# A change to a kernel

A Trainium2 kernel in Tile for eight cores. Each change is traced through the code before it is run; then its result is given, and at the end why.

## The reference

~~~python
import jax, jax.numpy as jnp
from jax import lax
import numpy as np
D_MODEL = 1024
BATCH = 1
SEQ = 1024
DEPTH = 1
SB_HEADS = 8
SB_HEAD_DIM = 64
SB_WIDTH = SB_HEADS * SB_HEAD_DIM
SB_BLOCK = 128
GLA_HEADS = 4
GLA_DK = 64
GLA_DV = 128
GLA_KW = GLA_HEADS * GLA_DK
GLA_VW = GLA_HEADS * GLA_DV
GLA_RANK = 16
GLA_TAU = 16.0
GLA_CHUNK = 64
D_FF = 2816
CONV_WIDTH = 3
EPS = 1e-6
IN_SIZES = (SB_WIDTH, SB_WIDTH, SB_WIDTH,
            GLA_KW, GLA_KW, GLA_VW, GLA_VW,
            GLA_RANK,
            D_MODEL, D_MODEL)
IN_TOTAL = sum(IN_SIZES)
kernel_name = "hybrid_stickbreak_gla_convffn"
def rms_norm(x, g):
    xf = x.astype(jnp.float32)
    xf = xf * lax.rsqrt(jnp.mean(xf * xf, axis=-1, keepdims=True) + EPS)
    return xf.astype(x.dtype) * g
def to_heads(t, n_heads):
    b, s, _ = t.shape
    return t.reshape(b, s, n_heads, -1).transpose(0, 2, 1, 3)
def from_heads(t):
    b, h, s, d = t.shape
    return t.transpose(0, 2, 1, 3).reshape(b, s, h * d)
def stick_breaking_attention(q, k, v):
    s_len, dh = q.shape[2], q.shape[3]
    scale = dh ** -0.5
    outs = []
    for i0 in range(0, s_len, SB_BLOCK):
        end = i0 + SB_BLOCK
        qb = q[:, :, i0:end]
        kb = k[:, :, :end]
        vb = v[:, :, :end]
        z = jnp.einsum('bhqd,bhkd->bhqk', qb, kb).astype(jnp.float32) * scale
        t_idx = i0 + jnp.arange(SB_BLOCK)[:, None]
        s_idx = jnp.arange(end)[None, :]
        strict = s_idx < t_idx
        log_keep = jnp.where(strict, jax.nn.log_sigmoid(-z), 0.0)
        tail = lax.cumsum(log_keep, axis=3, reverse=True) - log_keep
        log_w = jax.nn.log_sigmoid(z) + tail
        w = jnp.where(strict, jnp.exp(log_w), 0.0)
        outs.append(jnp.einsum('bhqk,bhkd->bhqd', w.astype(v.dtype), vb))
    return jnp.concatenate(outs, axis=2)
def gla_chunked(q, k, v, log_a):
    b, h, s_len, dk = q.shape
    dv = v.shape[-1]
    c = GLA_CHUNK
    n = s_len // c
    qf = q.astype(jnp.float32).reshape(b, h, n, c, dk)
    kf = k.astype(jnp.float32).reshape(b, h, n, c, dk)
    vf = v.astype(jnp.float32).reshape(b, h, n, c, dv)
    cum = jnp.cumsum(log_a.reshape(b, h, n, c, dk), axis=3)
    cum_last = cum[:, :, :, -1:]
    q_dec = qf * jnp.exp(cum)
    k_inv = kf * jnp.exp(-cum)
    k_to_end = kf * jnp.exp(cum_last - cum)
    att = jnp.einsum('bhnck,bhnsk->bhncs', q_dec, k_inv)
    causal = jnp.tril(jnp.ones((c, c), dtype=bool))
    att = jnp.where(causal, att, 0.0)
    o_intra = jnp.einsum('bhncs,bhnsv->bhncv', att, vf)
    d_state = jnp.einsum('bhnck,bhncv->bhnkv', k_to_end, vf)
    chunk_decay = jnp.exp(cum_last[:, :, :, 0])
    def step(state, inp):
        dec, ds = inp
        return dec[..., None] * state + ds, state
    init = jnp.zeros((b, h, dk, dv), jnp.float32)
    _, states_before = lax.scan(step, init,
                                (jnp.moveaxis(chunk_decay, 2, 0), jnp.moveaxis(d_state, 2, 0)))
    states_before = jnp.moveaxis(states_before, 0, 2)
    o_inter = jnp.einsum('bhnck,bhnkv->bhncv', q_dec, states_before)
    return (o_intra + o_inter).reshape(b, h, s_len, dv)
def mixing_sublayer(xn, w_in, b_gate, w_alpha_up, b_alpha, gla_norm_g,
                    w_branch_sb, w_branch_gla, w_out):
    proj = xn @ w_in
    offsets = np.cumsum(IN_SIZES)[:-1].tolist()
    (sb_q, sb_k, sb_v, g_q, g_k, g_v, g_r, g_a,
     gate_sb, gate_gla) = jnp.split(proj, offsets, axis=-1)
    o_sb = stick_breaking_attention(to_heads(sb_q, SB_HEADS),
                                    to_heads(sb_k, SB_HEADS),
                                    to_heads(sb_v, SB_HEADS))
    o_sb = from_heads(o_sb)
    a_pre = (g_a @ w_alpha_up + b_alpha).astype(jnp.float32)
    log_a = jax.nn.log_sigmoid(a_pre) / GLA_TAU
    o_gla = gla_chunked(to_heads(g_q, GLA_HEADS) * (GLA_DK ** -0.5),
                        to_heads(g_k, GLA_HEADS),
                        to_heads(g_v, GLA_HEADS),
                        to_heads(log_a, GLA_HEADS))
    o_gla = o_gla * lax.rsqrt(jnp.mean(o_gla * o_gla, axis=-1, keepdims=True) + EPS)
    o_gla = from_heads(o_gla).astype(xn.dtype) * gla_norm_g * jax.nn.silu(g_r)
    y = (jax.nn.sigmoid(gate_sb + b_gate[0]) * (o_sb @ w_branch_sb)
         + jax.nn.sigmoid(gate_gla + b_gate[1]) * (o_gla @ w_branch_gla))
    return y @ w_out
def causal_depthwise_conv(u, w, bias):
    k_w = w.shape[0]
    s_len = u.shape[1]
    up = jnp.pad(u, ((0, 0), (k_w - 1, 0), (0, 0)))
    out = bias
    for i in range(k_w):
        out = out + up[:, i:i + s_len] * w[i]
    return out
def conv_ffn(hn, w_ffn_in, conv_w, conv_b, w_ffn_out):
    u = hn @ w_ffn_in
    a, g = jnp.split(u, 2, axis=-1)
    a = causal_depthwise_conv(a, conv_w, conv_b)
    return (jax.nn.gelu(a) * g) @ w_ffn_out
def setup_float32(seed: int = 0) -> dict:
    key = jax.random.key(0)
    ks = jax.random.split(key, 16)
    f32 = jnp.float32
    def nrm(k, shape, scale):
        return jax.random.normal(k, shape, f32) * scale
    return {
        "x": jax.random.normal(ks[0], (BATCH, SEQ, D_MODEL), f32),
        "norm_mix_g": 1.0 + nrm(ks[1], (DEPTH, D_MODEL), 0.02),
        "w_in": nrm(ks[2], (DEPTH, D_MODEL, IN_TOTAL), D_MODEL ** -0.5),
        "b_gate": nrm(ks[3], (DEPTH, 2, D_MODEL), 0.02),
        "w_alpha_up": nrm(ks[4], (DEPTH, GLA_RANK, GLA_KW), GLA_RANK ** -0.5),
        "b_alpha": nrm(ks[5], (DEPTH, GLA_KW), 0.1),
        "gla_norm_g": 1.0 + nrm(ks[6], (DEPTH, GLA_VW), 0.02),
        "w_branch_sb": nrm(ks[7], (DEPTH, SB_WIDTH, D_MODEL), SB_WIDTH ** -0.5),
        "w_branch_gla": nrm(ks[8], (DEPTH, GLA_VW, D_MODEL), GLA_VW ** -0.5),
        "w_out": nrm(ks[9], (DEPTH, D_MODEL, D_MODEL), D_MODEL ** -0.5),
        "norm_ffn_g": 1.0 + nrm(ks[10], (DEPTH, D_MODEL), 0.02),
        "w_ffn_in": nrm(ks[11], (DEPTH, D_MODEL, 2 * D_FF), D_MODEL ** -0.5),
        "conv_w": nrm(ks[12], (DEPTH, CONV_WIDTH, D_FF), CONV_WIDTH ** -0.5),
        "conv_b": nrm(ks[13], (DEPTH, D_FF), 0.01),
        "w_ffn_out": nrm(ks[14], (DEPTH, D_FF, D_MODEL), D_FF ** -0.5),
        "norm_final_g": 1.0 + nrm(ks[15], (D_MODEL,), 0.02),
    }
def reference_float32(x, norm_mix_g, w_in, b_gate, w_alpha_up, b_alpha, gla_norm_g,
              w_branch_sb, w_branch_gla, w_out, norm_ffn_g, w_ffn_in, conv_w,
              conv_b, w_ffn_out, norm_final_g):
    h = x
    for i in range(DEPTH):
        xn = rms_norm(h, norm_mix_g[i])
        h = h + mixing_sublayer(xn, w_in[i], b_gate[i], w_alpha_up[i], b_alpha[i],
                                gla_norm_g[i], w_branch_sb[i], w_branch_gla[i], w_out[i])
        hn = rms_norm(h, norm_ffn_g[i])
        h = h + conv_ffn(hn, w_ffn_in[i], conv_w[i], conv_b[i], w_ffn_out[i])
    return rms_norm(h, norm_final_g)
_drawn_inputs = setup_float32
def setup_float32(seed=0):
    import zlib
    import numpy as np
    out = dict(_drawn_inputs(seed))
    spreads = {}
    factors = {'norm_mix_g': 3.195,
     'b_gate': 8.0,
     'b_alpha': 3.611,
     'gla_norm_g': 8.0,
     'norm_ffn_g': 11.425,
     'conv_b': 31.669,
     'norm_final_g': 8.188}
    for name, (base, spread) in spreads.items():
        noise = np.random.default_rng([zlib.crc32(name.encode()), seed]).standard_normal(out[name].shape)
        drawn = base * np.exp(spread * noise) if base else spread * noise
        out[name] = __import__('jax').numpy.asarray(drawn.astype(out[name].dtype))
    for name, factor in factors.items():
        out[name] = (out[name] * factor).astype(out[name].dtype)
    return out
def setup_inputs():
    return {k: jnp.asarray(v).astype(jnp.bfloat16) for k, v in setup_float32(0).items()}
def reference(**inputs):
    out = reference_float32(**{k: v.astype(jnp.float32) for k, v in inputs.items()})
    return jax.tree.map(lambda v: v.astype(jnp.bfloat16), out)
~~~

## The kernel

This version passes the check below. Parts that the changes do not touch are left out, as marked.

~~~python
import numpy as np
import ml_dtypes
from concourse import bass, mybir
from concourse.libnrt import PhysicalAddress, get_dma_mask_from_physical, logical_to_physical_core_id
BF = mybir.dt.bfloat16
F16 = mybir.dt.float16
F32 = mybir.dt.float32
I32 = mybir.dt.int32
U16 = mybir.dt.uint16
ACTF = mybir.ActivationFunctionType
ALU = mybir.AluOpType
PSUM = bass.MemoryType.PSUM
P = 128
D = 1024
H = 512
EPS = 1e-6
CORES8 = ("core_a", "core_b", "hbm")
GROUPS = [list(range(8))]
FF = 352
JW = (128, 128, 96)
NEG = -30000.0
def input_shard_spec():
    return {
        "w_alpha_up": (None, None, ("core_a", "core_b")),
        "b_alpha": (None, ("core_a", "core_b")),
        "conv_w": (None, None, CORES8),
        "conv_b": (None, CORES8),
        "gla_norm_g": (None, CORES8),
    }
def _consts():
    s = np.arange(P)[:, None]
    t = np.arange(P)[None, :]
    t6 = np.arange(64)[None, :]
    same = (s // 64) == (t // 64)
    bf = np.concatenate(
# ... lines 36 to 54 left out
def kernel(tc, ins, outs):
    nc = tc.nc
    pe, act, dve, pool, sp = nc.tensor, nc.scalar, nc.vector, nc.gpsimd, nc.sync
    out = outs[0]
    w_in = ins["w_in"]
    bf_np, f16_np, f32_np = _consts()
    cbf_d = nc.inline_tensor(bf_np, name="cbf")
    cf16_d = nc.inline_tensor(f16_np, name="cf16")
    cf32_d = nc.inline_tensor(f32_np, name="cf32")
    def dep(i2, i1, sync):
        kind = mybir.DependencyClass.Sync if sync else mybir.DependencyClass.NoSync
        tc.add_manual_dep(
            i2.ins, i1.ins.name,
            mybir.DependencyInfo(kind, mybir.DependencyReason.DATA),
            reason="order",
        )
    with (
        tc.tile_pool(name="const", bufs=1) as cp,
        tc.tile_pool(name="wts", bufs=1) as wp,
        tc.tile_pool(name="acts", bufs=1) as ap,
        tc.tile_pool(name="work", bufs=1) as kp,
        tc.tile_pool(name="ps", bufs=6, space=PSUM) as pp,
        tc.tile_pool(name="psacc", bufs=1, space=PSUM) as pacc,
    ):
        def bank(dt=F32):
            return pp.tile([P, 512 if dt == F32 else 1024], dt, name="bank", tag="bank")
        def accb():
            return [pacc.tile([P, H], F32, name=f"acc{i}", tag=f"acc{i}") for i in range(2)]
        xnT = [ap.tile([P, 8, 8, 64], BF, name=f"xnT{h}") for h in range(2)]
        rxS = [ap.tile([64, 8, 64], BF, name=f"rxS{h}") for h in range(2)]
        rxG = ap.tile([P, 8, 2, 64], BF, name="rxG")
        gate = [ap.tile([P, 8, 2, 64], F16, name=f"gate{h}") for h in range(2)]
        hnT = xnT
        mR = [[ap.tile([P, 8, 64], BF, name=f"mR{h}{j}") for j in range(3)] for h in range(2)]
        gat = [t[:].rearrange("p r k t -> p r (k t)") for t in xnT]
        shared = [t[:] for t in (*xnT, *rxS, rxG, *gate, *mR[0], *mR[1])]
        NSEM = 19
        col_cm = tc.collective(replica_groups=GROUPS, shared_outs=shared, sems=NSEM)
        cc = col_cm.__enter__()
        E = mybir.EngineType
        man = tc.manual_schedule(engines={E.PE, E.Activation, E.DVE, E.Pool, E.SP})
        man.__enter__()
        sem_i = [0]
        def bcast(dst, src, full, **kw):
            s = cc.sems[sem_i[0]]
            sem_i[0] += 1
            inc = cc.remote_dma_broadcast_einops(dst, src, remote_sem=s, **kw)
            trig = cc.last_trigger
            cc.wait_inc(s, inc, acquire=[full])
            return trig
        x_t = [ap.tile([P, H], BF, name=f"x_t{h}") for h in range(2)]
        pid = sp.partition_id()
        c64 = sp.snap(pid * 64)
        for h in range(2):
            sp.dma_start(out=x_t[h][:], in_=ins["x"][0, bass.ds(c64 + h * 512, 64), :].rearrange("t (c f) -> c t f", c=2))
        def load_g(eng, src, nm):
            t = cp.tile([P, H], BF, name=nm)
            for ch in range(2):
                eng.dma_start(out=t[ch * 64:ch * 64 + 64, :], in_=src[:, ch * H:ch * H + H].to_broadcast([64, H]))
            return t
        pairm = cp.tile([P, P], F32, name="pairm")
        act.dma_start(out=pairm[:], in_=cf32_d[:, :])
        gmix = load_g(act, ins["norm_mix_g"][0:1, :], "gmix")
        cbf = cp.tile([P, 2 * P + 128], BF, name="cbf_s")
        act.dma_start(out=cbf[:], in_=cbf_d[:, :])
# ... lines 120 to 123 left out
        mhalf = cp.tile([P, 1], F32, name="mhalf")
        pool.memset(mhalf[:], -0.5)
        warm = cp.tile([P, 1], F32, name="warm")
        act.activation(warm[:], mhalf[:], ACTF.Softplus)
        w_a = wp.tile([P, 8, 320], BF, name="w_a", tag="w_a")
        w_sqk = wp.tile([P, 8, 128], BF, name="w_sqk")
        w_ga = wp.tile([P, 8, 16], BF, name="w_ga")
        w_gc = wp.tile([P, 8, 256], BF, name="w_gc")
        w_r = wp.tile([P, 8, 64], BF, name="w_r")
        def wcols(c, n):
            return w_in[0, :, bass.ds(c, n)].rearrange("(k p) c -> p k c", p=P)
        h64 = sp.snap((pid // 2) * 64)
        c128 = sp.snap(pid * 128)
        f352 = sp.snap(pid * FF)
        w_al = cp.tile([16, 64], BF, name="w_al")
        b_al = cp.tile([1, 64], BF, name="b_al")
        sp.dma_start(out=w_ga[:], in_=wcols(3072, 16))
        sp.dma_start(out=w_al[:], in_=ins["w_alpha_up"][0, :, :])
        sp.dma_start(out=b_al[:], in_=ins["b_alpha"][0:1, :])
        sp.dma_start(out=w_sqk[:, :, 0:64], in_=wcols(c64, 64))
        sp.dma_start(out=w_sqk[:, :, 64:128], in_=wcols(c64 + 512, 64))
        sp.dma_start(out=w_a[:, :, 64:128], in_=wcols(c64 + 1024, 64))
        sp.dma_start(out=w_a[:, :, 128:192], in_=wcols(c64 + 2048, 64))
        scr = [wp.tile([P, 8 * D], BF, name=f"scr{i}", tag=f"fo{i + 1}") for i in range(2)]
        scr_at = [0, 0]
        def carve(i, shape, dt):
            size = 4 if dt == F32 else 2
            n = 1
            for v in shape[1:]:
# ... lines 153 to 159 left out
            if len(shape) == 3:
                v = v.rearrange("p (a b) -> p a b", b=shape[2])
            return v
        epsb = cp.tile([P, 1], F32, name="epsb")
        pool.memset(epsb[:], EPS / 2)
        par_rows = [slice(0, 64), slice(64, 128)]
        G = slice(64, 128)
        def norm_steps(src, g, dst, cp_eng=None):
            junk = kp.tile([P, H], BF, name="junk")
            ss = kp.tile([P, 1], F32, name="ss", bufs=2)
            act.activation(junk[:], src, ACTF.Square, accum_out=ss[:])
            yield
            pm = bank()
            pe.matmul(pm[:, 0:1], pairm[:], ss[:], start=True, stop=True)
            a = kp.tile([P, 1], F32, name="ra", bufs=2)
            dve.tensor_scalar(a[:], pm[:, 0:1], 1.0 / D, EPS, ALU.mult, ALU.add)
            r = kp.tile([P, 1], F32, name="rr", bufs=2)
            pool.tensor_tensor(r[:], a[:], mhalf[:, 0:1], ALU.pow)
            yield
            tp = bank(BF)
            s2 = [kp.tile([P, 256], BF, name=f"nrm_s{q}", bufs=2) for q in range(2)]
            for q in range(2):
                cs = slice(q * 256, q * 256 + 256)
                dve.scalar_tensor_tensor(s2[q][:], src[:, cs], r[:], g[:, cs], ALU.mult, ALU.mult)
            for q in range(2):
                for j in range(2):
                    pe.transpose(tp[:, (2 * q + j) * P:(2 * q + j + 1) * P], s2[q][:, j * P:(j + 1) * P], ident)
            yield
            f = cp_eng or dve.tensor_copy
            tv = tp[:, 0:H].rearrange("p (j c t) -> p c j t", j=4, c=2)
            f(dst[:].rearrange("p (c j) t -> p c j t", c=2), tv)
        def run(g):
            for _ in g:
                pass
        xT = [ap.tile([P, 8, 64], BF, name=f"xT{h}") for h in range(2)]
        sq_j = kp.tile([P, H], BF, name="junk")
        x_ss = [kp.tile([P, 1], F32, name="ss", bufs=2) for _ in range(2)]
        x_pm = [bank() for _ in range(2)]
        x_a = [kp.tile([P, 1], F32, name="ra", bufs=2) for _ in range(2)]
        x_r = [kp.tile([P, 1], F32, name="rr", bufs=2) for _ in range(2)]
        x_s = [[kp.tile([P, 256], BF, name=f"nrm_s{q}", bufs=2) for q in range(2)] for _ in range(2)]
        for h in range(2):
            act.activation(sq_j[:], x_t[h][:], ACTF.Square, accum_out=x_ss[h][:])
            pe.matmul(x_pm[h][:, 0:1], pairm[:], x_ss[h][:], start=True, stop=True)
        def x_rstd(h):
            dve.tensor_scalar(x_a[h][:], x_pm[h][:, 0:1], 1.0 / D, EPS, ALU.mult, ALU.add)
            pool.tensor_tensor(x_r[h][:], x_a[h][:], mhalf[:, 0:1], ALU.pow)
        def x_scale(h):
            for q in range(2):
                cs = slice(q * 256, q * 256 + 256)
                dve.scalar_tensor_tensor(x_s[h][q][:], x_t[h][:, cs], x_r[h][:], gmix[:, cs], ALU.mult, ALU.mult)
        def x_trans(h):
            tp = bank(BF)
            for q in range(2):
                for j in range(2):
                    pe.transpose(tp[:, (2 * q + j) * P:(2 * q + j + 1) * P], x_s[h][q][:, j * P:(j + 1) * P], ident)
            tv = tp[:, 0:H].rearrange("p (j c t) -> p c j t", j=4, c=2)
            dve.tensor_copy(xT[h][:].rearrange("p (c j) t -> p c j t", c=2)[:, :, 0:2, :], tv[:, :, 0:2, :])
            return dve.tensor_copy(xT[h][:].rearrange("p (c j) t -> p c j t", c=2)[:, :, 2:4, :], tv[:, :, 2:4, :])
        x_rstd(0)
        x_scale(0)
        x_rstd(1)
        trig_x = []
        wb = bank()
        def warm_up(n):
            for _ in range(n):
                pe.matmul(wb[:, 0:384], ident, cbf[:], start=True, stop=True)
        gaw = carve(0, [16, 8, P], BF)
        for h in range(2):
            if h:
                x_scale(1)
            xc = x_trans(h)
            if h == 0:
                dep(sp.dma_start(out=w_a[:, :, 192:256], in_=wcols(h64 + 1792, 64)), xc, True)
                gap = bank(BF)
                for k in range(8):
                    pe.transpose(gap[0:16, k * P:(k + 1) * P], w_ga[:, k, :], ident)
                act.copy(gaw.rearrange("p k c -> p (k c)"), gap[0:16, :])
            else:
                alp = bank()
                for k in range(8):
                    pe.matmul(alp[:, k * 64:(k + 1) * 64], gaw[:, k, :], w_al[:], start=True, stop=True)
                act.copy(w_a[:, :, 0:64], alp[:].rearrange("p (k c) -> p k c", k=8))
            warm_up(2 if h == 0 else 5)
            trig_x.append(bcast(xnT[h][:], xT[h][:], xnT[h][:], repeat="R p k t -> S p R k t"))
        bulk = []
        depth = [3]
        def load(out_, in_, after=None):
            d = sp.dma_start(out=out_, in_=in_)
            dep(d, after or (bulk[-depth[0]] if len(bulk) >= 3 else trig_x[1]), True)
            if after is None:
                bulk.append(d)
        load(w_a[:, :, 256:320], wcols(h64 + 1536, 64), trig_x[1])
        cf16 = cp.tile([P, 4 * P], F16, name="cf16_s")
        load(cf16[:], cf16_d[:, :], trig_x[0])
        ntri = cf16[:, 0:P]
        nones = cf16[:, P:2 * P]
        triu = cf16[:, 2 * P:3 * P]
        tris = cf16[:, 3 * P:4 * P]
        bg = cp.tile([P, 2], BF, name="bg")
        load(bg[:], ins["b_gate"][0, :, bass.ds(c128, 128)].rearrange("g p -> p g"), trig_x[0])
        gng = cp.tile([P, 1], BF, name="gng")
        load(gng[64:128, :], ins["gla_norm_g"][0:1, :].rearrange("o p -> p o"), trig_x[0])
        load(w_gc[:, :, 0:128], wcols(c128 + 3088, 128), trig_x[1])
        load(w_gc[:, :, 128:256], wcols(c128 + 4112, 128), trig_x[1])
        load(w_r[:], wcols(c64 + 2560, 64), trig_x[1])
        w_br = wp.tile([P, 2, 4, D], BF, name="w_br")
        w_o = wp.tile([P, 8, D], BF, name="w_o")
        w_f = wp.tile([P, 8, 2 * FF], BF, name="w_f")
        w_fo = [wp.tile([P, 8, D], BF, name="w_fo0")]
        kp_ = lambda src: src.rearrange("(k p) c -> p k c", p=P)
        for br, nm in ((0, "w_branch_sb"), (1, "w_branch_gla")):
            for q in range(4):
                load(w_br[:, br, q:q + 1, :], kp_(ins[nm][0, q * P:(q + 1) * P, :]))
        cwb = cp.tile([P, 3, 4], BF, name="cwb")
        for j, w in enumerate(JW):
            load(cwb[0:w, j, 0:3], ins["conv_w"][0, :, j * P:j * P + w].rearrange("i p -> p i"), bulk[0])
            load(cwb[0:w, j, 3:4], ins["conv_b"][0:1, j * P:j * P + w].rearrange("o p -> p o"), bulk[0])
        gffn = load_g(sp, ins["norm_ffn_g"][0:1, :], "gffn")
        gfin = load_g(sp, ins["norm_final_g"][None, :], "gfin")
        for k in range(8):
            load(w_o[:, k:k + 1, :], kp_(ins["w_out"][0, k * P:(k + 1) * P, :]))
        def load_wf(after):
            n = len(bulk)
            for c0, src0, w in ((0, 0, FF), (FF, 2816 + 320, 32), (FF + 32, 2816, 320)):
                for k in range(0, 8, 4):
                    load(w_f[:, k:k + 4, c0:c0 + w], kp_(ins["w_ffn_in"][0, k * P:(k + 4) * P, bass.ds(f352 + src0, w)]))
                    if len(bulk) == n + 1:
                        dep(bulk[-1], after, True)
        wfo_v = ins["w_ffn_out"][0, :, :].rearrange("(r q) c -> q r c", r=8)
        def load_fo(j, after=None):
            w = JW[j]
            depth[0] = 2
            for r in range(8):
                load(w_fo[j][0:w, r:r + 1, :], wfo_v[j * P:j * P + w, r:r + 1, :])
                if after is not None and r < 2:
                    dep(bulk[-1], after, True)
        qk = ap.tile([P, D], BF, name="qk")
        kq = ap.tile([P, D], BF, name="kq")
        gqp = carve(1, [P, 8, 64], BF)
        scq = cp.tile([P, 1], F32, name="scq")
        pool.memset(scq[0:64, :], 0.125)
        pool.memset(scq[64:128, :], 1.0)
        tok = ap.tile([P, 8, 192], BF, name="tok")
        lsp = carve(1, [P, H], F16)
        sv = lambda i: tok[:, i, 0:64]
        def tok_proj(h):
            for b in range(2):
                pt = bank()
                for i in (2 * b, 2 * b + 1):
                    c = (i % 2) * 256
                    for k in range(8):
                        for e in range(2):
                            pe.matmul(
                                pt[64 * e:64 * e + 64, c:c + 256],
                                xnT[h][:, 2 * i + e, k, :], w_a[:, k, 0:256],
                                start=(k == 0), stop=False, skip_group_check=True,
                            )
                    for e in range(2):
                        pe.matmul(pt[64 * e:64 * e + 64, c:c + 64], onesb[0:1, :], b_al[:], start=False, stop=True, skip_group_check=True)
                i0 = 4 * h + 2 * b
                pv = pt[:].rearrange("p (i c) -> p i c", i=2)
                act.activation(lsp[:, i0 * 64:i0 * 64 + 128].rearrange("p (i c) -> p i c", i=2), pv[:, :, 0:64], ACTF.Softplus, scale=-1.0)
                dve.tensor_copy(tok[:, i0:i0 + 2, :], pv[:, :, 64:256])
                yield
        def qk_proj(h):
            ps = bank()
            for k in range(8):
                pe.matmul(ps[:], w_sqk[:, k, :], xnT[h][:, :, k, :], start=(k == 0), stop=(k == 7))
                if k == 3:
                    yield
            c = slice(h * H, h * H + H)
            act.activation(qk[:, c], ps[:], ACTF.Identity, scale=scq[:])
            dve.tensor_copy(kq[64:128, c], qk[0:64, c])
            dve.tensor_copy(kq[0:64, c], qk[64:128, c])
        gqk = accb()
        def gqk_proj(h):
            for k in range(8):
                pe.matmul(gqk[h][:], w_a[:, k, 192:320], xnT[h][:, :, k, :], start=(k == 0), stop=(k == 7))
                if k == 3:
                    yield
        def g4(r, h, par):
            return gqk[h][r, :].rearrange("p (m e t) -> p m e t", e=2, t=64)[:, :, par, :]
        bgh = cp.tile([P, 2], F32, name="bgh")
        gngh = cp.tile([P, 1], F32, name="gngh")
        gmsg = [ap.tile([P, 8, 2, 64], F16, name=f"gmsg{h}") for h in range(2)]
        def gates_pe(h, br, gp=None, ks=range(8)):
            gp = gp or bank()
            for k in ks:
                pe.matmul(gp[:], w_gc[:, k, br * P:(br + 1) * P], xnT[h][:, :, k, :], start=(k == 0), stop=(k == 7))
            return gp
        def gates_act(h, br, gp):
            act.activation(gmsg[h][:, :, br, :], gp[:].rearrange("p (s t) -> p s t", t=64), ACTF.Tanh, bias=bgh[:, br:br + 1], scale=0.5)
        def gates_send(h):
            return bcast(gate[h][:], gmsg[h][:], gate[h][:], rearrange="R p S g t -> S p R g t")
        def blk(kb, qh):
            return max(kb * P, qh * 512), qh * 512 + 512
        pairs = [(1, 0), (0, 0), (3, 1), (2, 1), (1, 1), (0, 1)]
        spt = {}
        suf = {}
        def zmm(ps, kb, qh):
            lo, hi = blk(kb, qh)
            r = par_rows[kb % 2]
            pe.matmul(ps[:, 0:hi - lo], (qk if kb % 2 else kq)[r, kb * P:kb * P + P], (kq if kb % 2 else qk)[r, lo:hi], start=True, stop=False, skip_group_check=True)
        def zmask(ps, kb, qh, stop):
            if blk(kb, qh)[0] == kb * P:
                pe.matmul(ps[:, 0:P], ident, mneg, start=False, stop=stop, skip_group_check=True)
        def sb_z(m, qh):
            kbs = (2 * m + 1, 2 * m)
            zs = [bank() for _ in kbs]
            for z, kb in zip(zs, kbs):
                zmm(z, kb, qh)
            for z, kb in zip(zs, kbs):
                zmask(z, kb, qh, True)
            for z, kb in zip(zs, kbs):
                lo, hi = blk(kb, qh)
                s = ap.tile([P, hi - lo], F16, name=f"sp{kb}_{qh}")
                spt[kb, qh] = s
                act.activation(s[:, 0:hi - lo], z[:, 0:hi - lo], ACTF.Softplus)
        def sb_suf(m, qh):
            for kb in (2 * m + 1, 2 * m):
# ... lines 381 to 384 left out
                if (kb + 1, qh) in suf:
                    plo, ps_ = suf[kb + 1, qh]
                    t = ap.tile([P, hi - nlo], F16, name=f"suf{kb}_{qh}")
# ... lines 388 to 390 left out
                    suf[kb, qh] = (nlo, t)
                else:
                    suf[kb, qh] = (nlo, s1)
        def r_proj():
            for k in range(8):
                for h in (0, 1):
                    pe.matmul(rp[par_rows[1 - h], :], w_r[:, k, :], xnT[h][:, :, k, :], start=(k == 0), stop=(k == 7), skip_group_check=True)
                if k == 3:
                    yield
            act.activation(r_t[:], rp[:], ACTF.Tanh, scale=0.5)
        run(qk_proj(0))
        run(tok_proj(0))
        sb_z(1, 0)
        sb_z(0, 0)
        run(tok_proj(1))
        sb_suf(1, 0)
        sb_suf(0, 0)
        g = gqk_proj(0)
        next(g)
        sufp = bank()
        pe.matmul(sufp[:], tris, lsp[:], start=True, stop=True)
        cum = bank()
        for i in range(8):
            for par in range(2):
                pe.matmul(cum[par_rows[par], i * 64:(i + 1) * 64], lsp[:, i * 64:(i + 1) * 64], triu[:, par * 64:par * 64 + 64], start=True, stop=True)
        run(g)
        run(gqk_proj(1))
        ep = carve(1, [P, 8, 64], F32)
        em = carve(1, [P, 8, 64], F32)
# ... lines 420 to 427 left out
        dec = ap.tile([P, 8, 2], F32, name="dec")
        for vh in range(2):
            for par in range(2):
                dve.tensor_copy(dec[par_rows[vh], :, par], ep[par_rows[par], :, 63])
        pool.memset(dec[:, 0, 0:1], 0.0)
        dve.tensor_scalar(bgh[:], bg[:], 0.5, None, ALU.mult)
# ... lines 434 to 447 left out
        msgG = ap.tile([P, 8, 2, 64], BF, name="msgG")
        sqf = carve(0, [P, 2, 512], BF)
        sq = sqf.rearrange("p h (s t) -> p h s t", t=64)
        def gla_dec(h):
            for par in range(2):
                act.activation(gqp[par_rows[par], 4 * h:4 * h + 4, :], g4(G, h, par), ACTF.Identity, scale=0.125)
            for par in range(2):
                dve.tensor_tensor(k2[par_rows[par], 4 * h:4 * h + 4, :], g4(par_rows[0], h, par), em[par_rows[par], 4 * h:4 * h + 4, :], ALU.mult)
            pool.tensor_tensor(q2[:, 4 * h:4 * h + 4, :], gqp[:, 4 * h:4 * h + 4, :], ep[:, 4 * h:4 * h + 4, :], ALU.mult)
        def gla_dst():
            ds = [bank() for _ in range(2)]
            for par in range(2):
                r = par_rows[par]
                for i in range(8):
                    for vh in range(2):
                        pe.matmul(ds[par][par_rows[vh], i * 32:i * 32 + 32], kte[r, i * 64:(i + 1) * 64], tok[r, i, 64 + vh * 32:96 + vh * 32], start=True, stop=True, skip_group_check=True)
            return ds
        def gla_scan(ds):
            for par in range(2):
                f = act.copy if par else dve.tensor_copy
                f(vn(dsv)[:, :, :, par], ds[par][:, 0:256].rearrange("p (i v) -> p v i", v=32))
            dve.tensor_tensor_scan(st[:], dcv[:], dsv[:], 0.0, ALU.mult, ALU.add)
        def gla_stb():
            for vh in range(2):
                r = par_rows[vh]
                cs = slice(vh * 32, vh * 32 + 32)
                (act.copy if vh else pool.tensor_copy)(stb[64:128, :, cs], vn(st)[r, :, :, 0].rearrange("p v i -> p i v"))
                dve.tensor_copy(stb[0:64, 1:8, cs], vn(st)[r, :, 0:7, 1].rearrange("p v i -> p i v"))
        def gla_att():
            a = bank()
            for i in range(8):
                for par in range(2):
                    r = par_rows[par]
                    pe.matmul(a[r, i * 64:(i + 1) * 64], k2[r, i, :], q2[r, i, :], start=True, stop=True, skip_group_check=True)
            return a
        def gla_mask(a):
            dve.tensor_tensor(
                attb[:], a[:].rearrange("p (i t) -> p i t", t=64),
                cmask[:, None, :].to_broadcast([P, 8, 64]), ALU.mult,
            )
        def gla_u():
            for h in range(2):
                r = par_rows[1 - h]
                dve.scalar_tensor_tensor(u[G, h, :], r_t[r, :], 1.0, rp[r, :], ALU.add, ALU.mult)
# ... lines 492 to 519 left out
        oT = [ap.tile([P, 2, 4, 64], BF, name=f"oT{h}") for h in range(2)]
        def gla_norm():
            sv_ = rxG[:, :, 1, :].rearrange("p (m e) t -> p m e t", e=2)
            a = kp.tile([P, 4, 64], F32, name="na")
            rg = kp.tile([P, 4, 64], F32, name="nrg")
            dve.tensor_tensor(a[:], sv_[:, :, 0, :], sv_[:, :, 1, :], ALU.add)
            dve.reciprocal(a[:], a[:])
            act.activation(rg[:], a[:], ACTF.Sqrt)
            gv_ = rxG[:, :, 0, :].rearrange("p (m e) t -> p m e t", e=2)
            for h in range(2):
                r = par_rows[h]
                for e in range(2):
                    dve.tensor_tensor(oT[h][par_rows[e], 1, :, :], gv_[r, :, e, :], rg[r, :, :], ALU.mult)
        def branch(h, br):
            y = bank()
            for c in range(8):
                for m in range(4):
                    pe.matmul(y[:, c * 64:(c + 1) * 64], w_br[:, br, m, c * P:(c + 1) * P], oT[h][:, br, m, :], start=(m == 0), stop=(m == 3))
            return y
        y2w = wp.tile([P, 8 * 320], BF, name="y2w", tag="w_a")
        y2 = [y2w[:, h * 1024:(h + 1) * 1024].bitcast(F32).rearrange("p (c t) -> p c t", t=64) for h in range(2)]
        started = {}
        def sb_L(m, qh):
# ... lines 543 to 547 left out
            for L, kb in zip(Ls, kbs):
# ... lines 549 to 555 left out
                w = kp.tile([P, H], BF, name="wexp", bufs=4)
# ... lines 557 to 559 left out
        def sb_av(t, osb):
            m, qh, ws = t
            for w, kb in zip(ws, (2 * m + 1, 2 * m)):
                lo, hi = blk(kb, qh)
                key = (kb % 2, qh)
                pe.matmul(
                    osb[par_rows[kb % 2], lo - qh * H:hi - qh * H], sv(kb), w[:, 0:hi - lo],
                    start=key not in started, stop=(m == 0), skip_group_check=True,
                )
                started[key] = True
        msgS = [ap.tile([64, 8, 64], BF, name=f"msgS{h}") for h in range(2)]
        def sb_msg(h, osb):
            lo = P if h == 0 else 0
            odd = kp.tile([64, H], F32, name="odd")
            act.copy(odd[:, lo:H], osb[64:128, lo:H])
            mv = msgS[h][:].rearrange("p s t -> p (s t)")
            if lo:
                act.copy(mv[:, 0:lo], osb[0:64, 0:lo])
            dve.tensor_tensor(mv[:, lo:H], osb[0:64, lo:H], odd[:, lo:H], ALU.add)
            bcast(rxS[h][:], msgS[h][:], rxS[h][:], rearrange="R p S t -> S p R t")
        hres = [ap.tile([P, H], F32, name=f"hres{h}") for h in range(2)]
        hls = []
        hT = [ap.tile([P, 8, 64], BF, name=f"hT{h}") for h in range(2)]
        def mix_tail(h):
# ... lines 584 to 588 left out
            y1 = kp.tile([P, 8, 64], F32, name="y1")
            yT = kp.tile([P, 8, 64], BF, name="yT")
# ... lines 591 to 593 left out
            for q in range(2):
                cs = slice(4 * q, 4 * q + 4)
                dve.scalar_tensor_tensor(y2[h][:, cs, :], gate[h][:, cs, 1, :], 1.0, ygl[:, q * 256:q * 256 + 256].rearrange("p (c t) -> p c t", t=64), ALU.add, ALU.mult)
                dve.tensor_tensor(yT[:, cs, :], y1[:, cs, :], y2[h][:, cs, :], ALU.add)
            yield
            hp = bank()
            for k in range(8):
                for ch in range(2):
                    pe.matmul(hp[par_rows[ch], :], yT[:, k, :], w_o[:, k, ch * H:ch * H + H], start=(k == 0), stop=(k == 7), skip_group_check=True)
            dve.scalar_tensor_tensor(hres[h][:], hp[:], 0.5, x_t[h][:], ALU.mult, ALU.add)
            hl = ap.tile([P, 2, H], BF, name=f"hl{h}", tag=f"gmsg{h}")
            hls.append(hl)
            g = norm_steps(hres[h][:], gffn, hT[h])
            next(g)
            yield
            next(g)
            pool.tensor_copy(hl[:, 0, :], hres[h][:])
            pool.tensor_tensor(hl[:, 1, :], hres[h][:], hl[:, 0, :], ALU.subtract)
            yield
            run(g)
            trig_h.append(bcast(hnT[h][:], hT[h][:], hnT[h][:], repeat="R p k t -> S p R k t"))
        cw = cp.tile([P, 3, 4], F32, name="cw")
        carry = cp.tile([P, 3, 2], F32, name="carry")
        def ffn_in(h, j):
            w = JW[j]
            pa, pg = bank(), bank()
            def mm(c0, ps, n):
                for k in range(8):
                    pe.matmul(ps[0:n, :], w_f[:, k, c0:c0 + n], hnT[h][:, :, k, :], start=(k == 0), stop=(k == 7))
            mm(j * P, pa, P)
            cv = kp.tile([P, H], F32, name="cv", bufs=2)
            act.activation(cv[0:w, :], pa[0:w, :], ACTF.Identity, bias=cw[0:w, j, 3:4], scale=cw[0:w, j, 2:3])
            w1, w0 = cw[0:w, j, 1:2], cw[0:w, j, 0:1]
            yield
            dve.scalar_tensor_tensor(cv[0:w, 1:H], pa[0:w, 0:H - 1], w1, cv[0:w, 1:H], ALU.mult, ALU.add)
            dve.scalar_tensor_tensor(cv[0:w, 2:H], pa[0:w, 0:H - 2], w0, cv[0:w, 2:H], ALU.mult, ALU.add)
            if h == 0:
                dve.tensor_copy(carry[0:w, j, :], pa[0:w, H - 2:H])
            else:
                dve.scalar_tensor_tensor(cv[0:w, 0:1], carry[0:w, j, 1:2], w1, cv[0:w, 0:1], ALU.mult, ALU.add)
                dve.scalar_tensor_tensor(cv[0:w, 0:2], carry[0:w, j, :], w0, cv[0:w, 0:2], ALU.mult, ALU.add)
            ge = kp.tile([P, H], BF, name="ge", bufs=2)
            act.activation(ge[0:w, :], cv[0:w, :], ACTF.Gelu_apprx_tanh)
            if j < 2:
                mm(FF + 32 + j * P, pg, P)
            else:
                c0 = FF + 32 + 2 * P
                for k in range(8):
                    pe.matmul(pg[par_rows[k % 2], :], w_f[:, k, c0:c0 + 64], hnT[h][:, :, k, :], start=(k < 2), stop=(k > 5), skip_group_check=True)
            yield
            mT = ap.tile([P, 8, 64], BF, name=f"mT{h}{j}", tag=("sp0_0", "sp4_1", "sp3_1", "sp2_1", "sp1_1", "sp0_1")[3 * h + j])
            m2 = mT[:].rearrange("p r t -> p (r t)")
            if j < 2:
                dve.tensor_tensor(m2, pg[:], ge[:], ALU.mult)
            else:
                g2 = kp.tile([64, H], F32, name="odd")
                act.copy(g2[:], pg[64:128, :])
                dve.tensor_tensor(m2[64:96, :], pa[96:128, :], ge[64:96, :], ALU.mult)
                dve.tensor_tensor(g2[:], pg[0:64, :], g2[:], ALU.add)
                dve.tensor_tensor(m2[0:64, :], g2[:], ge[0:64, :], ALU.mult)
            bcast(mR[h][j][0:w, :, :], mT[0:w, :, :], mR[h][j][0:w, :, :], rearrange="R p S t -> S p R t")
        def ffn_out_mm(h, j):
            w = JW[j]
            if j == 0:
                for q in range(2):
                    pe.matmul(po2[h][:], ident, hls[h][:, q, :], start=(q == 0), stop=False, skip_group_check=True)
            for r in range(8):
                for ch in range(2):
                    pe.matmul(
                        po2[h][par_rows[ch], :], mR[h][j][0:w, r, :], w_fo[j][0:w, r, ch * H:ch * H + H],
                        start=False, stop=(j == 2 and r == 7), skip_group_check=True,
                    )
                if r == 3:
                    yield
        epsn = cp.tile([P, 1], F32, name="epsn")
        pool.memset(epsn[:], EPS)
        def final(h):
            junk = kp.tile([P, H], BF, name="junk")
            ss = kp.tile([P, 1], F32, name="ss", bufs=2)
            act.activation(junk[:], po2[h][:], ACTF.Square, accum_out=ss[:])
            yield
            pm = bank()
            pe.matmul(pm[:, 0:1], pairm[:], ss[:], start=True, stop=True)
            a = kp.tile([P, 1], F32, name="ra", bufs=2)
            act.activation(a[:], pm[:, 0:1], ACTF.Sqrt, bias=epsn[:], scale=1.0 / D)
            r2 = kp.tile([P, 1], F32, name="rr", bufs=2)
            dve.reciprocal(r2[:], a[:])
            fo = ap.tile([P, H], BF, name=f"fo{h}", tag=("suf3_1", "suf2_1")[h])
            flat = xnT[h][:].rearrange("p r k t -> p (r k t)")
            gqs = [flat[:, q * 2048:(q + 1) * 2048].rearrange("p (r c) -> p r c", r=8) for q in range(2)]
            css = [slice(q * 256, q * 256 + 256) for q in range(2)]
            sems = cc.sems[sem_i[0]:sem_i[0] + 2]
            sem_i[0] += 2
            for q in range(2):
                dve.scalar_tensor_tensor(fo[:, css[q]], po2[h][:, css[q]], r2[:], gfin[:, css[q]], ALU.mult, ALU.mult)
            for arm in tc.SwitchCoreId([E.Pool], n=128):
                rank = arm.logical % 8
# ... lines 691 to 719 left out
        rp = osB
# ... lines 721 to 760 left out
        for j in (1, 2):
            w_fo.append(wp.tile([P, 8, D], BF, name=f"w_fo{j}", tag=f"fo{j}"))
# ... lines 763 to 791 left out
        po2 = accb()
# ... lines 793 to 800 left out
        sq_warm = kp.tile([P, 1], F32, name="sqw")
# ... lines 802 to 812 left out
~~~

## The check

Each version is built for the chip and then run in the instruction-level simulator with its race detector on. The run must end, and the outputs must be finite and agree with the reference within bounds. A version can fail by a data race, a semaphore race, a deadlock, NaN or inf, wrong values, a read of memory that it has not written, or a refusal by the build. The simulator fills memory that was never written with NaN and refuses most reads of bytes that still belong to an earlier tile. Tile gives a tile its slot at its first write; tiles of one tag take their slots in the order in which the code first writes them, while other ready work may be reordered; a deadlock over slots is found when the kernel is built.

## Change 1, to the kernel above

~~~diff
--- before.py
+++ after.py
@@ -19,6 +19,7 @@
 FF = 352
 JW = (128, 128, 96)
 NEG = -30000.0
+KP = (0, 1, 4, 5, 2, 3, 6, 7)
 def input_shard_spec():
     return {
         "w_alpha_up": (None, None, ("core_a", "core_b")),
@@ -85,10 +86,10 @@
         rxG = ap.tile([P, 8, 2, 64], BF, name="rxG")
         gate = [ap.tile([P, 8, 2, 64], F16, name=f"gate{h}") for h in range(2)]
         hnT = xnT
-        mR = [[ap.tile([P, 8, 64], BF, name=f"mR{h}{j}") for j in range(3)] for h in range(2)]
+        mR = [[ap.tile([P, 6 if j == 2 else 8, 64], BF, name=f"mR{h}{j}") for j in range(3)] for h in range(2)]
         gat = [t[:].rearrange("p r k t -> p r (k t)") for t in xnT]
         shared = [t[:] for t in (*xnT, *rxS, rxG, *gate, *mR[0], *mR[1])]
-        NSEM = 19
+        NSEM = 20
         col_cm = tc.collective(replica_groups=GROUPS, shared_outs=shared, sems=NSEM)
         cc = col_cm.__enter__()
         E = mybir.EngineType
@@ -164,7 +165,12 @@
         pool.memset(epsb[:], EPS / 2)
         par_rows = [slice(0, 64), slice(64, 128)]
         G = slice(64, 128)
-        def norm_steps(src, g, dst, cp_eng=None):
+        def put_T(dst, tp, q):
+            return dve.tensor_copy(
+                dst[:, 4 * q:4 * q + 4, :].rearrange("p (c j) t -> p c j t", c=2),
+                tp[:, q * 256:q * 256 + 256].rearrange("p (j c t) -> p c j t", j=2, c=2),
+            )
+        def norm_steps(src, g, dst):
             junk = kp.tile([P, H], BF, name="junk")
             ss = kp.tile([P, 1], F32, name="ss", bufs=2)
             act.activation(junk[:], src, ACTF.Square, accum_out=ss[:])
@@ -185,9 +191,8 @@
                 for j in range(2):
                     pe.transpose(tp[:, (2 * q + j) * P:(2 * q + j + 1) * P], s2[q][:, j * P:(j + 1) * P], ident)
             yield
-            f = cp_eng or dve.tensor_copy
-            tv = tp[:, 0:H].rearrange("p (j c t) -> p c j t", j=4, c=2)
-            f(dst[:].rearrange("p (c j) t -> p c j t", c=2), tv)
+            for q in range(2):
+                put_T(dst, tp, q)
         def run(g):
             for _ in g:
                 pass
@@ -213,9 +218,7 @@
             for q in range(2):
                 for j in range(2):
                     pe.transpose(tp[:, (2 * q + j) * P:(2 * q + j + 1) * P], x_s[h][q][:, j * P:(j + 1) * P], ident)
-            tv = tp[:, 0:H].rearrange("p (j c t) -> p c j t", j=4, c=2)
-            dve.tensor_copy(xT[h][:].rearrange("p (c j) t -> p c j t", c=2)[:, :, 0:2, :], tv[:, :, 0:2, :])
-            return dve.tensor_copy(xT[h][:].rearrange("p (c j) t -> p c j t", c=2)[:, :, 2:4, :], tv[:, :, 2:4, :])
+            return [put_T(xT[h], tp, q) for q in range(2)]
         x_rstd(0)
         x_scale(0)
         x_rstd(1)
@@ -230,7 +233,7 @@
                 x_scale(1)
             xc = x_trans(h)
             if h == 0:
-                dep(sp.dma_start(out=w_a[:, :, 192:256], in_=wcols(h64 + 1792, 64)), xc, True)
+                dep(sp.dma_start(out=w_a[:, :, 192:256], in_=wcols(h64 + 1792, 64)), xc[1], True)
                 gap = bank(BF)
                 for k in range(8):
                     pe.transpose(gap[0:16, k * P:(k + 1) * P], w_ga[:, k, :], ident)
@@ -241,7 +244,13 @@
                     pe.matmul(alp[:, k * 64:(k + 1) * 64], gaw[:, k, :], w_al[:], start=True, stop=True)
                 act.copy(w_a[:, :, 0:64], alp[:].rearrange("p (k c) -> p k c", k=8))
             warm_up(2 if h == 0 else 5)
-            trig_x.append(bcast(xnT[h][:], xT[h][:], xnT[h][:], repeat="R p k t -> S p R k t"))
+            if h:
+                trig_x.append(bcast(xnT[h][:], xT[h][:], xnT[h][:], repeat="R p k t -> S p R k t"))
+            else:
+                for q in range(2):
+                    d = xnT[0][:, :, 4 * q:4 * q + 4, :]
+                    t_ = bcast(d, xT[0][:, 4 * q:4 * q + 4, :], d, repeat="R p k t -> S p R k t")
+                trig_x.append(t_)
         bulk = []
         depth = [3]
         def load(out_, in_, after=None):
@@ -288,10 +297,12 @@
                         dep(bulk[-1], after, True)
         wfo_v = ins["w_ffn_out"][0, :, :].rearrange("(r q) c -> q r c", r=8)
         def load_fo(j, after=None):
-            w = JW[j]
             depth[0] = 2
             for r in range(8):
-                load(w_fo[j][0:w, r:r + 1, :], wfo_v[j * P:j * P + w, r:r + 1, :])
+                if j < 2:
+                    load(w_fo[j][:, r:r + 1, :], wfo_v[j * P:j * P + P, r:r + 1, :])
+                else:
+                    load(w_fo[2][16 * r:16 * r + 16, 0:6, :], ins["w_ffn_out"][0, r * FF + 2 * P:(r + 1) * FF, :].rearrange("(a p) c -> p a c", p=16))
                 if after is not None and r < 2:
                     dep(bulk[-1], after, True)
         qk = ap.tile([P, D], BF, name="qk")
@@ -312,9 +323,11 @@
                         for e in range(2):
                             pe.matmul(
                                 pt[64 * e:64 * e + 64, c:c + 256],
-                                xnT[h][:, 2 * i + e, k, :], w_a[:, k, 0:256],
+                                xnT[h][:, 2 * i + e, k, :], w_a[:, KP[k], 0:256],
                                 start=(k == 0), stop=False, skip_group_check=True,
                             )
+                        if k == 3 and i == 0:
+                            yield
                     for e in range(2):
                         pe.matmul(pt[64 * e:64 * e + 64, c:c + 64], onesb[0:1, :], b_al[:], start=False, stop=True, skip_group_check=True)
                 i0 = 4 * h + 2 * b
@@ -325,7 +338,7 @@
         def qk_proj(h):
             ps = bank()
             for k in range(8):
-                pe.matmul(ps[:], w_sqk[:, k, :], xnT[h][:, :, k, :], start=(k == 0), stop=(k == 7))
+                pe.matmul(ps[:], w_sqk[:, KP[k], :], xnT[h][:, :, k, :], start=(k == 0), stop=(k == 7))
                 if k == 3:
                     yield
             c = slice(h * H, h * H + H)
@@ -335,7 +348,7 @@
         gqk = accb()
         def gqk_proj(h):
             for k in range(8):
-                pe.matmul(gqk[h][:], w_a[:, k, 192:320], xnT[h][:, :, k, :], start=(k == 0), stop=(k == 7))
+                pe.matmul(gqk[h][:], w_a[:, KP[k], 192:320], xnT[h][:, :, k, :], start=(k == 0), stop=(k == 7))
                 if k == 3:
                     yield
         def g4(r, h, par):
@@ -346,7 +359,7 @@
         def gates_pe(h, br, gp=None, ks=range(8)):
             gp = gp or bank()
             for k in ks:
-                pe.matmul(gp[:], w_gc[:, k, br * P:(br + 1) * P], xnT[h][:, :, k, :], start=(k == 0), stop=(k == 7))
+                pe.matmul(gp[:], w_gc[:, KP[k], br * P:(br + 1) * P], xnT[h][:, :, k, :], start=(k == 0), stop=(k == 7))
             return gp
         def gates_act(h, br, gp):
             act.activation(gmsg[h][:, :, br, :], gp[:].rearrange("p (s t) -> p s t", t=64), ACTF.Tanh, bias=bgh[:, br:br + 1], scale=0.5)
@@ -394,12 +407,16 @@
         def r_proj():
             for k in range(8):
                 for h in (0, 1):
-                    pe.matmul(rp[par_rows[1 - h], :], w_r[:, k, :], xnT[h][:, :, k, :], start=(k == 0), stop=(k == 7), skip_group_check=True)
+                    pe.matmul(rp[par_rows[1 - h], :], w_r[:, KP[k], :], xnT[h][:, :, k, :], start=(k == 0), stop=(k == 7), skip_group_check=True)
                 if k == 3:
                     yield
             act.activation(r_t[:], rp[:], ACTF.Tanh, scale=0.5)
-        run(qk_proj(0))
-        run(tok_proj(0))
+        g = qk_proj(0)
+        next(g)
+        t0 = tok_proj(0)
+        next(t0)
+        run(g)
+        run(t0)
         sb_z(1, 0)
         sb_z(0, 0)
         run(tok_proj(1))
@@ -619,7 +636,7 @@
             pa, pg = bank(), bank()
             def mm(c0, ps, n):
                 for k in range(8):
-                    pe.matmul(ps[0:n, :], w_f[:, k, c0:c0 + n], hnT[h][:, :, k, :], start=(k == 0), stop=(k == 7))
+                    pe.matmul(ps[0:n, :], w_f[:, KP[k], c0:c0 + n], hnT[h][:, :, k, :], start=(k == 0), stop=(k == 7))
             mm(j * P, pa, P)
             cv = kp.tile([P, H], F32, name="cv", bufs=2)
             act.activation(cv[0:w, :], pa[0:w, :], ACTF.Identity, bias=cw[0:w, j, 3:4], scale=cw[0:w, j, 2:3])
@@ -639,7 +656,7 @@
             else:
                 c0 = FF + 32 + 2 * P
                 for k in range(8):
-                    pe.matmul(pg[par_rows[k % 2], :], w_f[:, k, c0:c0 + 64], hnT[h][:, :, k, :], start=(k < 2), stop=(k > 5), skip_group_check=True)
+                    pe.matmul(pg[par_rows[k % 2], :], w_f[:, KP[k], c0:c0 + 64], hnT[h][:, :, k, :], start=(k < 2), stop=(k > 5), skip_group_check=True)
             yield
             mT = ap.tile([P, 8, 64], BF, name=f"mT{h}{j}", tag=("sp0_0", "sp4_1", "sp3_1", "sp2_1", "sp1_1", "sp0_1")[3 * h + j])
             m2 = mT[:].rearrange("p r t -> p (r t)")
@@ -651,17 +668,20 @@
                 dve.tensor_tensor(m2[64:96, :], pa[96:128, :], ge[64:96, :], ALU.mult)
                 dve.tensor_tensor(g2[:], pg[0:64, :], g2[:], ALU.add)
                 dve.tensor_tensor(m2[0:64, :], g2[:], ge[0:64, :], ALU.mult)
-            bcast(mR[h][j][0:w, :, :], mT[0:w, :, :], mR[h][j][0:w, :, :], rearrange="R p S t -> S p R t")
+            if j < 2:
+                bcast(mR[h][j][:], mT[:], mR[h][j][:], rearrange="R p S t -> S p R t")
+            else:
+                bcast(mR[h][j][:], mT[0:w, :, :], mR[h][j][:], rearrange="R (a p) S t -> S (R p) a t", sizes={"p": 16})
+        NR = (8, 8, 6)
         def ffn_out_mm(h, j):
-            w = JW[j]
             if j == 0:
                 for q in range(2):
                     pe.matmul(po2[h][:], ident, hls[h][:, q, :], start=(q == 0), stop=False, skip_group_check=True)
-            for r in range(8):
+            for r in range(NR[j]):
                 for ch in range(2):
                     pe.matmul(
-                        po2[h][par_rows[ch], :], mR[h][j][0:w, r, :], w_fo[j][0:w, r, ch * H:ch * H + H],
-                        start=False, stop=(j == 2 and r == 7), skip_group_check=True,
+                        po2[h][par_rows[ch], :], mR[h][j][:, r, :], w_fo[j][:, r, ch * H:ch * H + H],
+                        start=False, stop=(j == 2 and r == 5), skip_group_check=True,
                     )
                 if r == 3:
                     yield
~~~

### Trace

1. The hunks in the order of the diff.
 - `KP = (0, 1, 4, 5, 2, 3, 6, 7)` is a new constant.
 - `mR[h][2]` shrinks to [128, 6, 64]; `NSEM` goes from 19 to 20.
 - `put_T` is new. `norm_steps` and `x_trans` use it to fill `hT` and `xT`, and `x_trans` returns a list.
 - The `w_a` load depends on `xc[1]`.
 - The h=0 broadcast of `xT` is split in two, with one more semaphore; `trig_x[0]` is the second trigger.
 - `load_fo` for j=2 fills `w_fo[2][16r:16r+16, 0:6, :]`.
 - `tok_proj` gets `KP` and an extra yield. `qk_proj`, `gqk_proj`, `gates_pe`, `r_proj` and both matmul loops of `ffn_in` get `KP`.
 - The startup order of `qk_proj(0)` and `tok_proj(0)` is interleaved.
 - The j=2 broadcast is rearranged to `(R p) a t`, and `ffn_out_mm` contracts 128 rows over `NR` slots.

2. `put_T`: which feature block lands in which slot? The source rows are (c t) and tp block J holds feature blocks c*4+J. For q=0 the copy writes slot 2c+j from J=j, so slots 0 to 3 hold blocks 0, 1, 4, 5. For q=1 the slot is 4+2c+j from J=2+j, so slots 4 to 7 hold 2, 3, 6, 7. This is exactly `KP`. The two q copies cover all eight slots, so none is left unwritten. VectorE reads the BF16 PSUM tile and writes SBUF, which the Trainium skill (PSUM) allows for any dtype on a read.

3. Does every reader of `xnT`/`hnT` by k use the permutation? The printed readers are `tok_proj`, `qk_proj`, `gqk_proj`, `gates_pe`, `r_proj`, and in `ffn_in` both `mm` and the j=2 loop. All seven weight indexes became `KP[k]`, while the activation index stays k. At k=2 the pair is slot 2 (block 4) with weight block 4; at k=7 it is 7 with 7. The alpha fold writes `w_a[:, k, 0:64]` from `w_ga[:, k, :]` in natural order, and `tok_proj` reads that through `w_a[:, KP[k], 0:256]`, so it agrees. `flat` uses the bytes for the final output, not by feature block. The j=2 gate loop splits k by parity over two row halves and sums them with `g2`; any order of blocks gives the same sum.

4. `cp_eng` is removed from `norm_steps`. The printed call is `norm_steps(hres[h][:], gffn, hT[h])`, without it. The number of yields is unchanged: three. `mix_tail` has left-out lines, but its calls to the generator are printed. `dst[:, 4 * q:4 * q + 4, :]` slices a tile and yields the view that rearrange needs.

5. The split broadcast. For q=0, `d` is `xnT[0][:, :, 0:4, :]`, [128, 8, 4, 64], and the source is [128, 4, 64]; "R p k t -> S p R k t" gives p R k t, which matches. q=1 fills slots 4:8. Each call takes its own `cc.sems[sem_i[0]]`, so no semaphore is shared by two transfers in flight. Calls to `bcast` rise by one and `NSEM` rises by one. The reservation in `final` still takes two per h.

6. Who orders readers behind the halves? Each `wait_inc(s, inc, acquire=[full])` names its own half. `qk_proj(0)` with k=0..3 reads slots 0 to 3, covered by the first acquire; k=4..7 by the second. Together the two slices are the whole tile, so later readers are covered too. The reuse of the tile as `hnT` keeps the whole-tile acquire, and PE reads of `xnT[0]` keep their place before the later sends. `trig_x[0]` is only a later anchor for `load(..., trig_x[0])`; it is issued on the same path before those loads.

7. Does `dep(..., xc[1], True)` form a cycle? `xc[1]` is the second DVE copy, which waits only on `tp`. The SP load then follows, as before: the old return value was also the second copy.

8. The startup interleaving. `next(g)` writes `ps` for k=0..3. `next(t0)` allocates `pt` and stops at i=0, k=3. `run(g)` finishes `ps`; `run(t0)` continues at k=4. `ps` and `pt` are separate banks of tag `bank` (six slots), first written in code order. Could the early `tok_proj` wait on something behind it? It reads `w_a` columns 0:64, written by `act.copy` from `alp`, whose matmuls come earlier on PE, and columns 64:256 from SP loads. None waits on `qk_proj`'s second half, so there is no cycle.

9. Does the pause damage accumulation in `pt`? For i=0, k=0 has start, k=1..7 accumulate and the bias matmul ends the group before i=1 starts. The matmuls in between go to `ps`. The Trainium skill (PSUM) says that `first_mm` clears only the bank containing the output, so the partial sum is safe. For h=1 the extra yield is drained by `run(tok_proj(1))`: i=0 occurs there at b=0 and nothing else changes.

10. The j=2 layout. Sender R has 96 rows written as a*16+p with a in 0..5 and p in 0..15. The destination puts row a*16+p at partition 16R+p, slot a. `load_fo(2)` puts `w_ffn_out` row r*352+256+a*16+p at partition 16r+p, slot a, from "(a p) c -> p a c" with p=16. Rank 0 gives rows 256..351; rank 7, row 2464+256 to 2815, the last row of 2816. The pairing is exact. The old form ran over r*352+256+p, the same rows.

11. Are all bytes written before being read? Partitions 8*16=128, slots 6: `mR[h][2]` is full, and `w_fo[2]` slots 0:6 likewise. Slots 6 and 7 of `w_fo[2]` are never read, since `NR[2]` is 6. `stop` at r==5 ends the group, and the yield at r==3 still happens once. For j<2 `mT` is whole, w=128. `mT` rows 0:64 and 64:96 are written by the two `m2` products before the send. `load_fo` still appends eight loads, so the `bulk[-depth[0]]` chain and the `r < 2` deps hold.

12. Is the j=2 remote transfer legal? The source splits its partition dim into (a p), and p, a change order between the sides. The Trainium skill (DMA) warns that an SBUF-side pattern whose later dim steps whole partitions mis-addresses and lands in unrelated bytes. A single pattern in p, a, t order would have such a source; in a, p order, such a destination. So correctness depends on `remote_dma_broadcast_einops` issuing separate transfers per a, or per-row descriptors. The code gives explicit `sizes={"p": 16}` to the helper and R as part of the destination partition; whether the helper accepts it is not printed. This stays open, as a build refusal or wrong addressing. The local load `w_fo[2][16 * r:16 * r + 16, 0:6, :]` has partitions in dim 0 with the strided side in DRAM, so it is free of this.

13. Weighing. Indexing, semaphores, accumulation and coverage all close. The riskiest new access is the `(R p) a t` broadcast. Its values are matched by `"(a p) c -> p a c", p=16`, but its lowering is unseen; a refusal by the build would be the likeliest first failure. Nothing printed shows a fault, so the forecast is a pass with that reserve.

Verdict before the run: it passes the check (chance of passing: 76 in 100).

### Result

The version passed the check.

## Why change 1 passed

A near version gave wrong values:

~~~text
AssertionError: relative error 7.165274e-01 > 2e-2
assert 0.7165273537481384 < 0.02
~~~

From that version to this one:

~~~diff
--- before.py
+++ after.py
@@ -318,18 +318,15 @@
             for b in range(2):
                 pt = bank()
-                for kh in range(2):
-                    for i in (2 * b, 2 * b + 1):
-                        c = (i % 2) * 256
-                        for k in range(4 * kh, 4 * kh + 4):
-                            for e in range(2):
-                                pe.matmul(
-                                    pt[64 * e:64 * e + 64, c:c + 256],
-                                    xnT[h][:, 2 * i + e, k, :], w_a[:, KP[k], 0:256],
-                                    start=(k == 0), stop=False, skip_group_check=True,
-                                )
-                    if kh == 0:
-                        yield
                 for i in (2 * b, 2 * b + 1):
                     c = (i % 2) * 256
+                    for k in range(8):
+                        for e in range(2):
+                            pe.matmul(
+                                pt[64 * e:64 * e + 64, c:c + 256],
+                                xnT[h][:, 2 * i + e, k, :], w_a[:, KP[k], 0:256],
+                                start=(k == 0), stop=False, skip_group_check=True,
+                            )
+                        if k == 3 and i == 0:
+                            yield
                     for e in range(2):
                         pe.matmul(pt[64 * e:64 * e + 64, c:c + 64], onesb[0:1, :], b_al[:], start=False, stop=True, skip_group_check=True)
~~~

The place where the near version broke is the accumulation in `tok_proj`. One `pt` bank holds two groups, at columns `c` = 0 and 256, on the same partitions, and each opens with `start=(k == 0)`.

The near version ran k=0..3 for both values of i before k=4..7. The start of i=1 then came while i=0 was half summed. The Trainium skill (PSUM) says that `first_mm` clears the written-bits of the whole 2 KiB bank on the quadrants written. So i=0's k=4 matmul overwrote columns 0 to 255 and lost the sum of k=0..3. The loss is finite, and the run reported only `relative error 7.165274e-01 > 2e-2`. The message names no buffer, but the two versions differ only in this loop.

In this version all eight k of one i run before the next i starts, and the pause `if k == 3 and i == 0` falls before i=1 has opened its group. `qk_proj`'s matmuls during the pause write `ps`, another bank. When i=1 clears the bits, i=0's columns 64 to 255 are complete. Its columns 0 to 63 already have the bias matmul only if that is issued first, and it is: the bias loop stands inside the same `for i` body.

The permutation, the split broadcast and the 16-row packing also hold, as the trace recounts.

The trace in hindsight. Steps 2, 3, 9 and 10 carry the forecast. Step 9 asks the deciding question and closes it with "the bias matmul ends the group before i=1 starts", which is the line the near version broke. Its other support, that `first_mm` clears "only the bank containing the output", covers `ps` against `pt`; it does not state the danger inside `pt`, the other group in the same bank.

Step 12 left open whether the helper accepts `(R p) a t` and addresses it rightly; that rested on unprinted builder code, and the pass settles it for the build and the simulator. Runs on a chip: not run. Step 3's claim on `flat` leans on partly left-out code in `final`.

To carry over. When matmul loops are split or interleaved, list the accumulation groups that share a PSUM bank and quadrant, and check that no group's `start` is issued while another there still has matmuls to add.
